# A change to a kernel

A Trainium2 kernel in raw Bass. Each change is traced through the code before it is run; then its result is given, and at the end why.

## The inputs

From the reference program:

~~~python
D_MODEL = 1024
BATCH = 1
SEQ = 512
DEPTH = 1
GRID_W = 64
CTX_LEN = 256
D_MIX = D_MODEL
GLA_WIDTH = D_MIX // 2
POOL_WIDTH = D_MIX - GLA_WIDTH
GLA_HEADS = 4
GLA_DV = GLA_WIDTH // GLA_HEADS
GLA_DK = GLA_DV // 2
GLA_QK = GLA_HEADS * GLA_DK
GATE_RANK = 16
GATE_NORMALIZER = 16.0
GLA_CHUNK = 64
POOL_GROUPS = 4
POOL_GC = POOL_WIDTH // POOL_GROUPS
POOL_WINDOWS = (2, 4, 8, 16)
N_EXPERTS = 32
TOP_K = 4
D_FF = D_MODEL
SWIGLU_LIMIT = 7.0
SWIGLU_ALPHA = 1.702
EXPERT_BLOCK = 128
N_MOD = 6
EPS = 1e-6
D_IN = 2 * GLA_QK + 2 * GLA_WIDTH + 2 * GATE_RANK + POOL_WIDTH
SPLIT_POINTS = (GLA_QK, 2 * GLA_QK, 2 * GLA_QK + GLA_WIDTH, 2 * GLA_QK + 2 * GLA_WIDTH,
                2 * GLA_QK + 2 * GLA_WIDTH + GATE_RANK, 2 * GLA_QK + 2 * GLA_WIDTH + 2 * GATE_RANK)
CHUNK = 64
D_MIX_2 = D_MODEL
N_GROUPS = 4
GW = D_MIX_2 // N_GROUPS
HEAD_DIM = 64
N_HEADS_GROUP = GW // HEAD_DIM
ATTN_LEFT_CHUNKS = 8
N_BAND = ATTN_LEFT_CHUNKS + 1
REL_CLIP = 256
NEG_INF = -1e30
def setup_inputs(seed=0):
    out = dict(first_inputs(seed))
    for name, value in second_inputs(seed + 1).items():
        if name != "x":
            out[name + "_2"] = value
    return out
def setup_inputs(seed=0):
    import zlib
    import numpy as np
    out = dict(_drawn_inputs(seed))
    spreads = {}
    factors = {'norm_mix_w': 3.553,
     'gla_norm_w': 6.421,
     'b_router': 20.713,
     'b_gu': 33.716,
     'b_down': 39.03,
     'attn_rel_bias_2': 2.909,
     'rwkv_w2_2': 4.448,
     'rwkv_a0_2': 2.799,
     'rwkv_ln_b_2': 5.35,
     'lru_ba_2': 64.0,
     'lru_bx_2': 41.637,
     'norm_mlp_w': 8.0}
    for name, (base, spread) in spreads.items():
        noise = np.random.default_rng([zlib.crc32(name.encode()), seed]).standard_normal(out[name].shape)
        drawn = base * np.exp(spread * noise) if base else spread * noise
        out[name] = __import__('jax').numpy.asarray(drawn.astype(out[name].dtype))
    for name, factor in factors.items():
        out[name] = (out[name] * factor).astype(out[name].dtype)
    return out
~~~

## The kernel

This version passes the check below. Parts that the changes do not touch are left out, as marked.

~~~python
from contextlib import ExitStack
import numpy as np
import concourse.bass as bass
from concourse import mybir
F32 = mybir.dt.float32
I32 = mybir.dt.int32
U32 = mybir.dt.uint32
BF16 = mybir.dt.bfloat16
ALU = mybir.AluOpType
ACT = mybir.ActivationFunctionType
AX_X = mybir.AxisListType.X
P = 128
D = 1024
KD = D // P
T = 512
# ... lines 16 to 29 left out
            ("rwkv_ln_w_2", 2), ("rwkv_ln_b_2", 2), ("lru_conv_w_2", 8), ("lru_conv_b_2", 2),
            ("lru_ba_2", 2), ("lru_bx_2", 2), ("lru_lambda_2", 2)]
NVEC = 0
for _name, _rows in VEC_LIST:
    VEC[_name] = NVEC
    NVEC += _rows
# ... lines 36 to 42 stand in the diff
    def __init__(self, nc, top, k, a):
        self.buf = k.W
        self.jobs = []
        self.first = {}
        def add(name, views, words):
            self.first[name] = len(self.jobs)
# ... lines 49 to 51 left out
            return [v[:, :, c:c + n] for c, n in groups], [(KD, n) for c, n in groups]
        add("in2", *cols(a["w_in_2"], W_IN2))
        add("out2", *cols(a["w_out_2"], [(0, 512), (512, 512)]))
        add("mlp1", *cols(a["mlp_w1_2"], [(i * 512, 512) for i in range(8)]))
        w2 = a["mlp_w2_2"][0].rearrange("(b c k p) n -> c p b k n", b=2, k=2, p=P)
        add("mlp2", [w2[s % DOWN_CHUNKS] for s in range(2 * DOWN_CHUNKS)], [(4, 1024)] * (2 * DOWN_CHUNKS))
# ... lines 58 to 66 stand in the diff
    def tile(self, n):
        kk, w = self.jobs[n][1]
        s = self.slot[n]
        return self.buf[:, s * SLOT:s * SLOT + kk * w].rearrange("p (k n) -> p k n", k=kk)
    def load(self, sp, lo, hi):
        for n in range(lo, hi):
            before = [m for m in range(n) if self.slot[m] == self.slot[n]]
            if before:
                sp.wait_ge(self.used, before[-1] + 1)
            if n < self.first["mlp2"]:
                sp.dma_start(self.tile(n), self.jobs[n][0]).then_inc(self.loaded[self.slot[n]], 16)
            else:
                for b in range(2):
                    sp.dma_start(self.blocks(n)[:, b], self.jobs[n][0][:, b]).then_inc(self.loaded[self.slot[n]], 16)
    def blocks(self, n):
        return self.tile(n).rearrange("p (b k) n -> p b k n", b=2)
    def wait(self, pe, n):
        loads = sum(1 if m < self.first["mlp2"] else 2 for m in range(n + 1) if self.slot[m] == self.slot[n])
        pe.wait_ge(self.loaded[self.slot[n]], 16 * loads)
# ... lines 86 to 107 left out
def scratch(k, slot, offset, *dims):
    lo = slot * SLOT + offset
    v = k.W[:, lo:lo + int(np.prod(dims))]
    if len(dims) == 1:
        return v
    names = "abcd"[:len(dims)]
    return v.rearrange(f"p ({' '.join(names)}) -> p {' '.join(names)}", **dict(zip(names, dims)))
# ... lines 115 to 121 left out
def phase_first(nc, k, a, moe, ex):
    ps = k.ps
    with ExitStack() as st:
        sem = lambda n: k.semaphore(n)
        sb = lambda n, s, d=F32: st.enter_context(nc.sbuf_tensor(n, s, d))
        slot = [scratch(k, s, 0, KD, 512) for s in range(3)] + [scratch(k, 3, 2048, KD, 512)]
        w_pool_in, w_r = scratch(k, 4, 2048, KD, 512), moe.parts[:, 1024:1280].rearrange("p (k n) -> p k n", k=KD)
        w_v = [scratch(k, 5, 2048, 4, 512), k.gate_rows[:].rearrange("p a n -> p (a n)").rearrange("p (k n) -> p k n", k=4)]
        flat_h = k.h[:].rearrange("p a b -> p (a b)")
        ctx = scratch(k, 3, 0, NT - TT, D)
        xt = [k.h[:, i, :] for i in range(TT)] + [ctx[:, i, :] for i in range(NT - TT)]
        v, qT = flat_h[:, 0:NT * 512].rearrange("p (i n) -> p i n", i=NT), flat_h[:, NT * 512:NT * 512 + 2 * T].rearrange("p (m n) -> p m n", m=2)
        cum, el = scratch(k, 3, 0, 4, TC), scratch(k, 3, 3072, 4, TC)
        em, ei = scratch(k, 4, 2048, 4, T), scratch(k, 5, 0, 4, T)
        gate_tok = scratch(k, 5, 2048, TT, 512)
        hT_flat = k.high[:, 3 * CHUNK:6 * CHUNK]
        hT = hT_flat.rearrange("p (k t) -> p k t", k=KD)
        mixT = hT_flat[:, 0:KD * T].rearrange("p (k t) -> p k t", k=KD)
        tmp = hT_flat[:, KD * T:KD * T + 1024].rearrange("p (s n) -> p s n", s=2)
        xT = hT_flat[:, KD * T + 1024:KD * T + 2048].rearrange("p (k t) -> p k t", k=KD)
        S, S_ctx = k.turned[:, :].rearrange("p (n q c) -> p n q c", n=XCH, q=4), k.high[:, 0:1024].rearrange("p (s q c) -> p s q c", s=2, q=4)
# ... lines 143 to 171 left out
        br, base, shw, before = sb("b_router_sb", [P, E_]), sb("logit_base", [P, E_]), sb("shift_w", [P, E_]), sb("M_before", [P, 2, E_])
# ... lines 173 to 189 left out
        mm, rowd, picked, turn, cold, halfd = (sem(n) for n in ("ada_mm", "ada_rows", "pick_ready", "ada_turn", "ada_cols", "mod_half"))
# ... lines 191 to 195 left out
        o, osq, osum, oroot, mixed, mtr, mev = (sem(n) for n in ("o", "o_sq", "o_sum", "o_root", "mixed", "mix_turn", "mix_ev"))
# ... lines 197 to 228 left out
        def _(sp):
            def load(s, src):
                sp.dma_start(slot[s], src).then_inc(slot_in[s], 16)
# ... lines 232 to 241 left out
            sp.wait_ge(mm, 1)
            load(0, w_ada(4))
            sp.wait_ge(mm, 2)
# ... lines 245 to 247 left out
            sp.wait_ge(mm, 3)
            load(2, w_cols(a["w_in"], *W_IN["g"]))
            for t in range(5, 9):
                sp.wait_ge(mm, t)
                load(0, w_ada(t))
            spare = 2 * E_ * SUB
            fills = (MAX_SUBS * SUB - spare) // P
            for i in range(fills):
                sp.dma_start(k.y[spare + i * P:spare + (i + 1) * P, :], a["const_zero"].to_broadcast([P, D])).then_inc(zero_out, 16)
# ... lines 257 to 261 left out
            for t in range(9, 12):
                sp.wait_ge(mm, t)
# ... lines 264 to 268 left out
            sp.wait_ge(mm, 12)
# ... lines 270 to 291 left out
            sp.wait_ge(mixed, TT)
# ... lines 293 to 316 left out
        def _(act):
# ... lines 318 to 336 left out
            for i in range(NT):
                for h in range(2):
                    act.wait_ge(x_turn, 2 * i + h + 1)
                    act.activation(hT[:, 4 * h:4 * h + 4, tile(i)], ps[2 * (i % 2) + h][:].rearrange("p (q t) -> p q t", q=4), ACT.Copy).then_inc(x_out, 1)
# ... lines 341 to 353 left out
            def evict(j, dst, scale=1.0):
                act.wait_ge(pj, j + 1)
                act.activation(dst, ps[j % 2][:, 0:jobs[j][2]], ACT.Copy, scale=scale).then_inc(ev_a, 1)
            def keep_kd(n):
                i = STATE_TILES[n]
                act.wait_ge(tr, n + 1)
                act.activation(el[:, :, tile(i)], ps[4 + n % 2][:].rearrange("p (q c) -> p q c", q=4), ACT.Copy).then_inc(kdone, 1)
# ... lines 361 to 386 left out
            def turned(i):
                act.wait_ge(mtr, i + 1)
                act.activation(mixT[:, 0:4, tile(i)], ps[2 + i % 2][:].rearrange("p (h t) -> p h t", h=4), ACT.Copy).then_inc(mev, 1)
# ... lines 390 to 406 left out
            def strip(i):
                act.wait_ge(rrt, i + 1)
                act.activation(strips[:, i % 2].rearrange("p q k c -> p k q c"), k.h[:, i, :].rearrange("p (k q c) -> p k q c", q=4, c=SUB), ACT.Copy, scale=r_rt[:, i:i + 1]).then_inc(stripped, 1)
            def keep_x(i):
# ... lines 411 to 413 left out
                act.activation(xT[:, 0:4, :], ps[2][:].rearrange("p (k t) -> p k t", k=4), ACT.Copy).then_inc(xev_a, 1)
# ... lines 415 to 419 left out
            act.activation(moe.bias, bias, ACT.Copy).then_inc(rounded, 1)
# ... lines 421 to 424 left out
            act.activation(moe.bias[32:64, :], bias[32:64, :], ACT.Copy).then_inc(rounded, 1)
            act.activation(moe.bias[64:96, :], bias[64:96, :], ACT.Copy).then_inc(rounded, 1)
            keep_x(1)
            act.wait_ge(rest, 2)
            act.activation(moe.bias[64:96, :], bias[64:96, :], ACT.Copy).then_inc(rounded, 1)
# ... lines 430 to 483 left out
        def _(pe):
            def ada(t):
# ... lines 486 to 493 left out
                last.then_inc(mm, 1)
            def spread(t):
# ... lines 496 to 500 left out
                bank = spread_bank(t)
# ... lines 502 to 506 left out
                else:
                    pe.transpose(bank[:, 0:P], modr[:, t % 2, :], k.ident[:]).then_inc(turn, 1)
# ... lines 509 to 516 left out
            def project(j, lo=0, hi=KD):
                lhs, rhs, n = jobs[j]
# ... lines 519 to 566 left out
            def outputs(i):
                pe.wait_ge(summed, 2 * i + 2)
                if i >= 2:
                    pe.wait_ge(mixed, i - 1)
                if i == 1:
                    pe.wait_ge(masked, 2 * TT)
                bank = ps[o_bank(i):o_bank(i) + 2]
# ... lines 574 to 583 left out
            def turn_mix(i):
                pe.wait_ge(mixed, i + 1)
# ... lines 586 to 596 left out
            def out(i, half, lo=0, hi=KD):
                if lo == 0:
# ... lines 599 to 601 left out
                    elif i == 1:
                        pe.wait_ge(mixed, 3)
# ... lines 604 to 621 left out
            def score(i):
                pe.wait_ge(xev_a, i + 1)
                pe.wait_ge(xev_v, i + 1)
                if i == 0:
                    pe.wait_ge(mixed, TT)
# ... lines 627 to 751 left out
            pe.wait_ge(mixed, TT)
# ... lines 753 to 780 left out
        def _(dve):
            link = linker(dve, vch)
            def row(t):
                dve.wait_ge(mm, t + 1)
# ... lines 785 to 787 left out
            def col(t):
                which, half = ADA_COLUMNS[t] // 2, ADA_COLUMNS[t] % 2
                dve.wait_ge(turn, t + 1)
                if gate(t):
                    dve.wait_ge(bg_in, 16 * (t - 7))
                    i, c = {2: 0, 5: 1}[which], slice(half * 512, half * 512 + 512)
                    dve.tensor_tensor(k.gate_rows[:, i, c], spread_bank(t)[:], bg, ALU.add).then_inc(cold, 1)
# ... lines 795 to 806 left out
            def modulate(half):
                dve.wait_ge(halfd, half + 1)
                dve.wait_ge(x_out, 2 * NT)
                for kk in range(4 * half, 4 * half + 4):
                    for c, (lo, n) in enumerate(((0, T), (T, CTX))):
                        dve.tensor_scalar(hT[:, kk, lo:lo + n], hT[:, kk, lo:lo + n], k.modc[:, 1, kk, c:c + 1], k.modc[:, 0, kk, c:c + 1], ALU.mult, ALU.add).then_inc(modx, 1)
# ... lines 813 to 1066 left out
def constants():
# ... lines 1068 to 1074 left out
    for q in range(4):
        wd = 2 << q
        lo, hi = wd // 2, wd - 1 - wd // 2
# ... lines 1078 to 1100 left out
        k.W = gsb("W", [P, SLOTS * SLOT])
        k.ps = [top.enter_context(nc.psum_tensor(f"ps{i}", [P, 512], F32)) for i in range(8)]
# ... lines 1103 to 1105 left out
        k.gate_rows = gsb("gate_rows", [P, 2, D])
# ... lines 1107 to 1133 left out
E_ = 32
TOPK = 4
SUB = 32
MAX_SUBS = 128
# ... lines 1138 to 1144 left out
class Experts:
# ... lines 1146 to 1153 left out
    def load(self, sp, n):
        e, c = n // CHUNKS, n % CHUNKS
        if c < GU_CHUNKS:
            sp.dma_start(self.view(n).rearrange("p s n -> p (s n)"), self.gu[e, c]).then_inc(self.landed[n % MOE_SLOTS], 16)
        else:
            sp.dma_start(self.view(n).rearrange("p s n -> p (s n)"), self.down[e, c - GU_CHUNKS]).then_inc(self.landed[n % MOE_SLOTS], 16)
    def wait(self, pe, n):
        pe.wait_ge(self.landed[n % MOE_SLOTS], 16 * (n // MOE_SLOTS + 1))
def phase_moe(nc, k, a, w, m, ex):
    ps = k.ps
    with ExitStack() as st:
        sem = lambda n: k.semaphore(n)
        sb = lambda n, s, d=F32: st.enter_context(nc.sbuf_tensor(n, s, d))
# ... lines 1167 to 1169 left out
        gate, sig, up, hid = (sb(n, [P, 256]) for n in ("gate", "sig", "up", "hidden"))
        hT = sb("hidden_turned", [P, KD, SUB])
# ... lines 1172 to 1181 left out
        LAST = E_ - 1
# ... lines 1183 to 1221 left out
        def _(pe):
# ... lines 1223 to 1272 left out
            def down_pair(e, u):
                pe.wait_ge(y_ready, u + 1)
                sel = m.sel[:, e * SUB:(e + 1) * SUB]
                for rows, bank, ready in ((hT, down_bank, 1), (hT_2, down_bank_2, 2)):
                    pe.wait_ge(h_ready, u + ready)
                    for kk in range(KD):
                        n = e * CHUNKS + GU_CHUNKS + kk // 2
                        if ready == 1 and kk % 2 == 0:
                            ex.wait(pe, n)
# ... lines 1282 to 1289 left out
            for e in range(E_):
                lo = pe.value_load(m.table[0:1, e:e + 1], min_val=2 * e, max_val=MAX_SUBS - 2)
                hi = pe.value_load(m.table[0:1, e + 1:e + 2], min_val=2 * e + 2, max_val=MAX_SUBS - 2)
# ... lines 1293 to 1308 left out
        def _(act):
# ... lines 1310 to 1328 left out
            first = act.value_load(m.table[0:1, LAST:LAST + 1], min_val=2 * LAST, max_val=MAX_SUBS - 2)
# ... lines 1330 to 1340 left out
        def _(dve):
# ... lines 1342 to 1352 left out
            for j in range(4):
                r = slice(SUB * j, SUB * (j + 1))
                dve.tensor_copy(g4[r, :], k.gate_rows[r, 1, 256 * j:256 * (j + 1)]).then_inc(g4_ready, 1)
            dve.wait_ge(g4_ready, 4)
            def sub_block(u, after):
# ... lines 1358 to 1366 left out
                dve.tensor_tensor(hid[:].rearrange("p (c k x) -> p c x k", c=4, k=2), by_row(up), by_row(sig), ALU.mult).then_inc(hid_ready, 1)
# ... lines 1368 to 1371 left out
                dve.transpose(hT[:].rearrange("p k t -> p (k t)"), hid[:]).then_inc(h_ready, 1)
# ... lines 1373 to 1376 left out
            def hidden(first, u, bank, turned):
                dve.wait_ge(gu_done, u + 1)
                dve.tensor_scalar(gate[:], bank[:, 0:256], SWIGLU_LIMIT, None, ALU.min).then_inc(gated, 1)
                dve.tensor_scalar(up[:], bank[:, 256:512], SWIGLU_LIMIT, -SWIGLU_LIMIT, ALU.min, ALU.max).then_inc(upd, 1)
# ... lines 1381 to 1385 left out
                dve.tensor_tensor(hid[:].rearrange("p (c k x) -> p c x k", c=4, k=2), by_row(up), by_row(sig), ALU.mult).then_inc(hid_ready, 1)
                dve.wait_ge(hid_ready, u + 1)
                dve.wait_ge(y_ready, first + 1)
                dve.transpose(turned[:].rearrange("p k t -> p (k t)"), hid[:]).then_inc(h_ready, 1)
# ... lines 1390 to 1405 left out
            first = dve.value_load(m.table[0:1, LAST:LAST + 1], min_val=2 * LAST, max_val=MAX_SUBS - 2)
# ... lines 1407 to 1418 left out
def phase_combine(nc, k, a, w, m, hT):
    ps = k.ps
    with ExitStack() as st:
        sem = lambda n: k.semaphore(n)
        sb = lambda n, s, d=F32: st.enter_context(nc.sbuf_tensor(n, s, d))
# ... lines 1424 to 1430 left out
        added, gain, vch, sq, means, sd, rec, diags, tr, ev_a, ev_v, kept = (sem(n) for n in (
# ... lines 1432 to 1494 left out
        def _(act):
# ... lines 1496 to 1510 left out
            def keep(i):
                act.wait_ge(rec, i + 1)
                act.activation(k.h[:, i, :], gained[:, i, :], ACT.Copy, scale=root[:, i, 0:1]).then_inc(kept, 1)
# ... lines 1514 to 1524 left out
            act.wait_ge(kept, TT)
# ... lines 1526 to 1534 left out
class Mix:
    def __init__(self, nc, k, stack, mixT, hT):
        sb = lambda n, s, d=F32: stack.enter_context(nc.sbuf_tensor(n, s, d))
        self.r, self.k, self.v, self.qb, self.fb, self.gb, self.xd, self.gd = (
            sb("b_" + name, [P, 2, T])[:] for name in ("r", "k", "v", "qb", "fb", "gb", "xd", "gd"))
        self.lo = sb("b_lo", [P, T])[:]
# ... lines 1541 to 1545 left out
        W = lambda slot, i: scratch(k, slot, 1024 * i, 2, T)
# ... lines 1547 to 1554 left out
        self.conv, self.gr, self.gi, self.t3, self.t1, self.t2 = M[0], M[1], M[2], M[3], G[0], G[1]
        self.d, self.lw, self.c, self.e3, self.e4, self.a = Y[0], X[1], X[2], X[3], Y[1], X[0]
        self.kk, self.kksq, self.norm, self.be, self.bon = self.xd, M[1], M[0], M[0], Y[0]
# ... lines 1558 to 1574 left out
        self.Ark, self.vt, self.S = pairs(self.gd), tokens(self.fb), states(self.qb)
# ... lines 1576 to 1580 left out
def phase_mix_first(nc, k, a, w, hT, x):
    ps = k.ps
    L = w.first["in2"]
# ... lines 1584 to 1603 left out
    with ExitStack() as st:
        sem = lambda n: k.semaphore(n)
        sb = lambda n, s, d=F32: st.enter_context(nc.sbuf_tensor(n, s, d))
# ... lines 1607 to 1614 left out
        wz, lw_in, lam, convd, lmm, gates, tq, th, ge, geth, sqd = (sem(n) for n in (
            "lru_wz", "lru_w_in", "lru_lam", "lru_conv", "lru_mm", "lru_gates", "lru_tq", "lru_th", "lru_ge", "lru_geth", "lru_sq"))
        lru_done = sem("lru_done")
        lomix, lod, mm, lwd, ad, gd, sq, nmm, nsd, bon, bmm, cc, ee = (sem(n) for n in (
# ... lines 1619 to 1655 left out
        def _(pe):
            def project(lo, hi):
                for j in range(lo, hi):
                    n, lhs, rhs, nn, dst = jobs[j]
                    w.wait(pe, n)
# ... lines 1661 to 1699 left out
            for q, r in enumerate((slice(0, 32), slice(32, 64))):
                for m in range(2):
                    pe.matmul(ps[4 + 2 * q + m][:], wl[r, m * P:(m + 1) * P], x.lo[r, :], start=True, stop=True).then_inc(mm, 1)
            project(R + 1, K_ + 1)
            pe.wait_ge(lwd, 2)
            for m in range(2):
                pe.matmul(ps[4 + m][:], wl[64:P, m * P:(m + 1) * P], x.lo[64:P, :], start=True, stop=True).then_inc(mm, 1)
# ... lines 1707 to 1739 left out
        def _(act):
            def evict(lo, hi):
                for j in range(lo, hi):
                    n, lhs, rhs, nn, dst = jobs[j]
                    act.wait_ge(pj, j + 1)
                    act.activation(dst, ps[j % 4][:, 0:nn], ACT.Copy).then_inc(ev, 1)
# ... lines 1746 to 1760 left out
            act.activation(x.lo[64:P, :], x.lo[64:P, :], ACT.Sigmoid).then_inc(lod, 1)
            act.activation(x.lo[0:32, :], x.lo[0:32, :], ACT.Tanh).then_inc(lod, 1)
            evict(GD1, R)
            act.wait_ge(tq, 2)
            act.activation(x.t1, x.gr, ACT.Tanh, scale=0.5).then_inc(th, 1)
# ... lines 1766 to 1768 left out
            act.activation(x.t2, x.t1, ACT.Sqrt).then_inc(sqd, 1)
            evict(R, R + 1)
            for m in range(2):
                act.wait_ge(mm, m + 1)
                act.activation(x.lw[:, m, :], ps[4 + m][:], ACT.Sigmoid, bias=V("rwkv_w0_2", m)).then_inc(lwd, 1)
            for m in range(2):
                act.wait_ge(mm, m + 3)
# ... lines 1776 to 1778 left out
            for m in range(2):
                act.wait_ge(mm, m + 5)
                act.activation(x.g[:, m, :], ps[4 + m][:], ACT.Copy).then_inc(gd, 1)
# ... lines 1782 to 1829 left out
        def _(dve):
            link = linker(dve, vch)
            def mix(t, n, mu, ready):
                dve.wait_ge(ev, ready)
                d = x.d
                if n == 1:
                    link(dve.tensor_tensor(d[:, 0, 1:T], t[:, 0:T - 1], t[:, 1:T], ALU.subtract))
                    link(dve.tensor_scalar(d[:, 0, 0:1], t[:, 0:1], -1.0, None, ALU.mult))
                    dve.scalar_tensor_tensor(out=t, in0=d[:, 0, :], scalar=V("rwkv_mu_2", mu), in1=t, op0=ALU.mult, op1=ALU.add).then_inc(lomix, 1)
                    return
                link(dve.tensor_tensor(d[:, :, 1:T], t[:, :, 0:T - 1], t[:, :, 1:T], ALU.subtract))
                link(dve.tensor_scalar(d[:, :, 0:1], t[:, :, 0:1], -1.0, None, ALU.mult))
                for m in range(n):
                    link(dve.scalar_tensor_tensor(out=t[:, m, :], in0=d[:, m, :], scalar=V("rwkv_mu_2", mu + m), in1=t[:, m, :], op0=ALU.mult, op1=ALU.add))
# ... lines 1844 to 1884 left out
            dve.wait_ge(sqd, 1)
# ... lines 1886 to 1907 left out
            dve.tensor_tensor(x.lw, x.c, x.lw, ALU.subtract).then_inc(cc, 1)
            cv = flat(x.c).rearrange("p (n c) -> p n c", c=CH)
            dve.tensor_tensor(flat(x.e4).rearrange("p (n c) -> p n c", c=CH), cv[:, :, CH - 1:CH].to_broadcast([P, 2 * XCH, CH]), cv, ALU.subtract).then_inc(cc, 1)
# ... lines 1911 to 1946 left out
            dve.scalar_tensor_tensor(out=x.lf, in0=x.fb, scalar=0.0, in1=x.C, op0=ALU.min, op1=ALU.subtract).then_inc(lfd, 1)
# ... lines 1948 to 1952 left out
            def first_halves(j):
# ... lines 1954 to 1958 left out
                dve.tensor_tensor(v[:, :, 0, :], cv[:, :, 0, s - 1:s].to_broadcast([P, T // s, s]), cv[:, :, 0, :], ALU.subtract).then_inc(ends, 1)
# ... lines 1960 to 1986 left out
            dve.tensor_tensor(flat(x.E[0]).rearrange("p (n c) -> p n c", c=CH), cv[:, :, CH - 1:CH].to_broadcast([P, 2 * XCH, CH]), cv, ALU.subtract).then_inc(ends, 1)
# ... lines 1988 to 1995 left out
def phase_mix_second(nc, k, a, w, x, hT, room):
    ps = k.ps
    LV = 6
    O2 = w.first["out2"]
    with ExitStack() as st:
        sem = lambda n: k.semaphore(n)
        sb = lambda n, s, d=F32: st.enter_context(nc.sbuf_tensor(n, s, d))
        masks = sb("solve_masks", [P, LV, CH])
        t1 = sb("rw_t1", [P, 2, 2, 64])
# ... lines 2005 to 2011 left out
        o, yc, yd, mean, cen, sqd, var, vard, root = (sem(n) for n in ("y_mm", "y_copy", "y_d", "y_mean", "y_cen", "y_sq", "y_var", "y_vard", "y_root"))
# ... lines 2013 to 2016 left out
        out2 = Out2(nc, k, a, w, st, x.mixT, hT, room)
        block = st.enter_context(nc.Block())
        V = lambda name, j=0: k.vec[:, VEC[name] + j:VEC[name] + j + 1]
        products = ((x.be, x.al, x.LT, 0), (x.ka, x.al, x.Lak, 0), (x.be, x.rh, x.Arb, 1), (x.ka, x.rh, x.Ark, 1))
        half = lambda t, f: t[:, 2 * f:2 * f + 2, :, :].rearrange("p i h c -> p (i h) c")
        cols = lambda n: ps[n][:].rearrange("p (q c) -> p q c", c=CH)
        by_bank = lambda n: ps[n][:].rearrange("p (m i t) -> p m i t", m=2, i=TT)
        lower, upper = slice(0, 64), slice(64, P)
# ... lines 2025 to 2029 left out
        def _(sp):
# ... lines 2031 to 2033 left out
                    sp.wait_ge(trd, 2 * TT)
                src = bass.AP(tensor=x.ext_d.tensor, offset=h * 640, ap=[[1, P], [1, T]])
                sp.dma_start(x.bias[h], src).then_inc(b_in[h], 16)
            sp.wait_ge(mnd, XCH - 1)
            w.load(sp, O2 + 1, O2 + 2)
            sp.wait_ge(aev, 2)
# ... lines 2040 to 2046 stand in the diff
            pool.memset(x.S[:, 0, :, :], 0.0).then_inc(szero, 1)
            pool.wait_ge(c_in, 16)
            pool.wait_ge(prd, 2)
            for l in range(LV):
                for f in range(2):
                    if l >= 2:
# ... lines 2053 to 2057 left out
        def _(pe):
            def pairs(q):
                lhs, rhs, _, _ = products[q]
                if q >= 2:
                    pe.wait_ge(prd, 2 * (q - 1))
                for n in range(XCH):
                    c, t = n % 2, slice(n * CH, (n + 1) * CH)
                    for m in range(2):
                        col = ((n // 2) * 2 + m) * CH
                        for par in range(2):
                            r = halfs[par]
                            last = pe.matmul(ps[4 + 2 * (q % 2) + par][64 * c:64 * c + 64, col:col + CH], lhs[r, m, t], rhs[r, m, t], start=True, stop=True)
# ... lines 2070 to 2079 left out
            def quads(bank, f, lhs, rhs):
                for q in range(8):
                    i, h = 2 * f + q // 4, q % 4
                    for r in halfs:
                        last = pe.matmul(ps[bank][r, q * CH:(q + 1) * CH], lhs(r, i, h), rhs(r, i, h), start=True, stop=True)
# ... lines 2085 to 2206 left out
            for n in range(XCH - 1):
                r, i = halfs[n % 2], n // 2
                bank, at = chunk_cols(n)
# ... lines 2210 to 2256 left out
            w.wait(pe, O2)
# ... lines 2258 to 2260 left out
            for m in range(2):
                pe.wait_ge(sqd, m + 1)
                pe.matmul(ps[6 + m][:], x.ones64[:], x.ysq[:, m, :], start=True, stop=True).then_inc(var, 1)
            w.wait(pe, O2 + 1)
# ... lines 2265 to 2270 left out
        def _(act):
            def keep_z(l):
                for f in range(2):
                    act.wait_ge(z, 2 * l + f + 1)
                    act.activation(half(x.Z, f), cols(4 + f), ACT.Copy).then_inc(zd, 1)
# ... lines 2276 to 2279 left out
            def keep_p(j):
# ... lines 2281 to 2284 left out
                act.activation(x.pt[j % 2][:, 0:n], ps[2][:, 0:n], ACT.Copy).then_inc(ptd, 1)
            def step(j):
# ... lines 2287 to 2290 left out
                if j in (8, 16):
                    m = j // 8 - 1
                    act.wait_ge(pv, j)
                    act.activation(x.mixT[:, m, :], ps[3][:], ACT.Copy).then_inc(aev, 1)
            for i in range(TT):
                act.wait_ge(tr, 2 * i + 1)
                bank = ps[2 * (i % 2)]
                act.activation(x.vt[:, i, :], bank[:, 0:256], ACT.Copy)
                act.activation(x.RHS[:, i, :, 0:64], bank[:, 256:512].rearrange("p (h c) -> p h c", h=4), ACT.Copy).then_inc(trd, 1)
                act.wait_ge(tr, 2 * i + 2)
                bank = ps[2 * (i % 2) + 1]
                act.activation(x.Bt[:, i, :], bank[:, 0:256], ACT.Copy)
                act.activation(x.Kt[:, i, :], bank[:, 256:512], ACT.Copy).then_inc(trd, 1)
            for f in range(2):
                act.wait_ge(ktr, f + 1)
                act.activation(x.kdt[:, 2 * f:2 * f + 2, :].rearrange("p i c -> p (i c)"), ps[f][:], ACT.Copy).then_inc(ktd, 1)
            for f in range(2):
                act.wait_ge(rv, f + 1)
                act.activation(half(x.RHS, f)[:, :, 64:P], ps[2 + f][:].rearrange("p (q c) -> p q c", c=64), ACT.Copy).then_inc(rvd, 1)
            keep_z(1)
            for c in range(2):
                act.wait_ge(ho, c + 1)
                act.activation(by_chunk(x.osum)[:, c], by_bank(2 + c), ACT.Copy).then_inc(hc, 1)
# ... lines 2314 to 2329 left out
            for i in range(TT):
                act.wait_ge(pq, i + 1)
                act.activation(x.PQ[:, i, :, :].rearrange("p h c -> p (h c)"), ps[4 + i][:], ACT.Copy).then_inc(pqd, 1)
            step(6)
            for n in range(XCH - 1):
                act.wait_ge(mn, min(n | 2, XCH - 2) + 1)
                bank, at = chunk_cols(n)
                act.activation(x.MT[:, n, :, :].rearrange("p m c -> p (m c)"), bank[:, at:at + P], ACT.Copy)
                act.activation(x.N[:, n, :, :].rearrange("p m c -> p (m c)"), bank[:, at + P:at + 2 * P], ACT.Copy).then_inc(mnd, 1)
            for j in range(7, 15):
                step(j)
            for c in range(2):
                act.wait_ge(o, c + 1)
                act.activation(by_chunk(x.y)[:, c], by_bank(4 + c), ACT.Copy).then_inc(yc, 1)
            step(15)
            step(16)
            for m in range(2):
                act.wait_ge(cen, m + 1)
                act.activation(x.ysq[:, m, :], x.y[:, m, :], ACT.Square).then_inc(sqd, 1)
# ... lines 2349 to 2352 left out
        def _(dve):
# ... lines 2354 to 2448 left out
            for n in range(XCH - 1):
                if n >= 1:
                    dve.wait_ge(sd, n)
                for m in range(2):
                    dve.scalar_tensor_tensor(out=t1[:, n % 2, m, :], in0=x.S[:, n, m, :], scalar=x.Wc[:, m, n:n + 1], in1=x.N[:, n, m, :], op0=ALU.mult, op1=ALU.add).then_inc(tdd, 1)
                dve.wait_ge(tdd, 2 * n + 2)
                dve.wait_ge(smm, n + 1)
                dve.tensor_tensor(x.S[:, n + 1, :, :], t1[:, n % 2, :, :], ps[6 + n % 2][:, 0:P].rearrange("p (m c) -> p m c", m=2), ALU.add).then_inc(sd, 1)
# ... lines 2457 to 2461 left out
            for m in range(2):
                dve.wait_ge(mean, m + 1)
                dve.tensor_tensor(x.y[:, m, :], x.y[:, m, :], ps[4 + m][:], ALU.subtract).then_inc(cen, 1)
# ... lines 2465 to 2475 left out
class PostNorm:
    def __init__(self, nc, k, st, tag, wrow, room):
        sem = lambda n: k.semaphore(n + tag)
        sb = lambda n, s, d=F32: st.enter_context(nc.sbuf_tensor(n + tag, s, d))
        self.k, self.wrow = k, wrow
        self.w, self.tmp, self.junk = room
# ... lines 2482 to 2485 left out
    def scalar(self, act, i, mm):
        for s in range(2):
            act.wait_ge(mm, 2 * i + s + 1)
# ... lines 2489 to 2492 left out
    def vector(self, dve, i):
# ... lines 2494 to 2500 left out
        for s in range(2):
            if i:
                dve.wait_ge(self.done, 2 * i + s - 1)
            dve.scalar_tensor_tensor(out=self.tmp[:, s, :], in0=self.k.ps[2 * i + s][:], scalar=self.rt[:, i:i + 1], in1=self.w[:, s, :], op0=ALU.mult, op1=ALU.mult).then_inc(self.vch, 1)
        for s in range(2):
            cols = slice(s * 512, s * 512 + 512)
            dve.wait_ge(self.vch, 3 * i + 2 + s)
            dve.tensor_tensor(self.k.h[:, i, cols], self.k.h[:, i, cols], self.tmp[:, s, :], ALU.add).then_inc(self.done, 1)
class Out2:
    EARLY = (2, 3, 6, 7, 0, 1)
    LATE = (4, 5)
    def __init__(self, nc, k, a, w, st, mixT, hT, room):
        sem = lambda n: k.semaphore(n)
        sb = lambda n, s, d=F32: st.enter_context(nc.sbuf_tensor(n, s, d))
        self.k, self.w, self.mixT, self.hT = k, w, mixT, hT
        self.xn, self.junk, post_room = room
        self.mm = sem("o2_mm")
# ... lines 2518 to 2520 left out
        self.post = PostNorm(nc, k, st, "_mix", a["norm_mix_post_2"][0], post_room)
    def product(self, pe, i, half, kk, start, stop):
        return pe.matmul(self.k.ps[2 * i + half][:], self.mixT[:, kk, i * P:(i + 1) * P], self.w.tile(self.w.first["out2"] + half)[:, kk, :], start=start, stop=stop)
    def begin(self, pe, i, half):
        for kk in self.EARLY:
            self.product(pe, i, half, kk, kk == self.EARLY[0], False)
# ... lines 2527 to 2532 left out
    def tensor(self, pe):
        for i in range(TT):
            for half in range(2):
                if i >= 2:
                    self.begin(pe, i, half)
                for kk in self.LATE:
                    last = self.product(pe, i, half, kk, False, kk == self.LATE[-1])
                last.then_inc(self.mm, 1)
                if i == TT - 1:
                    pe.wait_ge(self.mm, 2 * i + half + 1)
# ... lines 2543 to 2547 left out
    def scalar(self, act):
        for i in range(TT):
            self.post.scalar(act, i, self.mm)
# ... lines 2551 to 2568 left out
                dve.tensor_scalar(self.xn[i % 2][:, s * 512:(s + 1) * 512], self.k.h[:, i, s * 512:(s + 1) * 512], self.rt[:, i:i + 1], None, ALU.mult).then_inc(self.xnd, 1)
            for s in range(2):
                dve.wait_ge(self.tr, 2 * i + s + 1)
                gain = self.k.vec[:, VR + 4 * s:VR + 4 * s + 4].rearrange("p (q o) -> p q o", o=1).to_broadcast([P, 4, P])
                dve.tensor_tensor(self.hT[:, 4 * s:4 * s + 4, i * P:(i + 1) * P], self.k.ps[2 * i + s][:].rearrange("p (q t) -> p q t", q=4), gain, ALU.mult).then_inc(self.ev, 1)
        dve.wait_ge(self.ev, 2 * TT)
# ... lines 2575 to 2613 stand in the diff
    STEPS = 2 * DOWN_CHUNKS
    FIRST = (1, 2, 5, 6, 7, 3, 4)
    LAST = (1, 2, 6, 5, 3, 7, 4)
    FORMED = {5: 2, 6: 4, 7: 6, 3: 7, 4: 8}
    BANK = ({1: 0, 2: 1, 3: 2, 4: 3, 5: 4, 6: 5, 7: 6}, {1: 7, 2: 0, 5: 1, 6: 5, 7: 2, 3: 4, 4: 6})
# ... lines 2619 to 2625 stand in the diff
        gain = hT[:, 0:2, :]
        tmp, junk = hT[:, 2:4, :], hT[:, 4, :]
        u2, ms, rt = sb("down_u2", [P, 512]), sb("down_ms", [P, TT, 2]), sb("down_rt", [P, TT])
        formed, done, copied, mixd, out_done, gain_in = (sem(n) for n in ("down_formed", "down_done", "down_p1", "down_mixed", "out_done", "post_gain_in"))
        sq, summed, root, recd, scaled, added = (sem(n) for n in ("post_sq", "post_sum", "post_root", "post_rec", "post_scaled", "post_added"))
        block = st.enter_context(nc.Block())
        tile = lambda i: slice(i * P, (i + 1) * P)
# ... lines 2633 to 2635 left out
        def left(s):
            i, c = divmod(s, DOWN_CHUNKS)
            lo, hi = slice(2 * c, 2 * c + 2), slice(16 + 2 * c, 18 + 2 * c)
            return hid[:, lo, tile(i)], hid[:, hi, tile(i)], hid[:, lo, tile(i + 2)], hid[:, hi, tile(i + 2)]
        def right(s):
            b = w.blocks(L + s)
            return b[:, 0, :, 0:512], b[:, 0, :, 512:1024], b[:, 1, :, 0:512], b[:, 1, :, 512:1024]
        def factors(s, p):
            a11, a12, a21, a22 = left(s)
            b11, b12, b21, b22 = right(s)
            s1, s2, s4 = (S_[:, s % 2, f] for f in range(3))
            t1, t2, t4 = (T_[:, s % 2, f] for f in range(3))
            return {1: (a11, b11), 2: (a12, b21), 3: (s4, b22), 4: (a22, t4), 5: (s1, t1), 6: (s2, t2), 7: (a21, b12)}[p]
        @block.tensor
        def _(pe):
            for s in range(STEPS):
                i, c = divmod(s, DOWN_CHUNKS)
                w.wait(pe, L + s)
                for p in LAST if c == DOWN_CHUNKS - 1 else FIRST:
# ... lines 2655 to 2661 left out
                    lhs, rhs = factors(s, p)
                    for q in range(2):
                        last = pe.matmul(ps[BANK[i][p]][:], lhs[:, q, :], rhs[:, q, :], start=c == 0 and q == 0, stop=c == DOWN_CHUNKS - 1 and q == 1)
                    if c == DOWN_CHUNKS - 1:
                        last.then_inc(done, 1)
                if c == DOWN_CHUNKS - 1:
                    pe.wait_ge(done, 7 * (i + 1))
                    pe.sem_inc(w.used, 1)
                else:
                    last.then_inc(w.used, 1)
# ... lines 2672 to 2678 stand in the diff
                    sp.dma_start(out[0, tile(TILES[o]), s * 512:(s + 1) * 512], k.h[:, TILES[o], s * 512:(s + 1) * 512]).then_inc(out_done, 16)
            sp.wait_ge(out_done, 32 * TT)
        @block.scalar
        def _(act):
            def keep_p1(i):
                act.wait_ge(done, 7 * i + 1)
                if i:
                    act.wait_ge(added, 4)
                act.activation(C[:, 3, :], ps[BANK[i][1]][:], ACT.Copy).then_inc(copied, 1)
# ... lines 2688 to 2699 left out
        def _(dve):
            def forms(s):
                a11, a12, a21, a22 = left(s)
                b11, b12, b21, b22 = right(s)
                s1, s2, s4 = (S_[:, s % 2, f] for f in range(3))
                t1, t2, t4 = (T_[:, s % 2, f] for f in range(3))
                if s >= 2:
                    dve.wait_ge(w.used, L + s - 1)
                dve.tensor_tensor(s1, a21, a22, ALU.add).then_inc(formed, 1)
                w.wait(dve, L + s)
                dve.tensor_tensor(t1, b12, b11, ALU.subtract).then_inc(formed, 1)
                dve.wait_ge(formed, 8 * s + 1)
                dve.tensor_tensor(s2, s1, a11, ALU.subtract).then_inc(formed, 1)
                dve.wait_ge(formed, 8 * s + 2)
                dve.tensor_tensor(t2, b22, t1, ALU.subtract).then_inc(formed, 1)
                dve.tensor_tensor(a21, a11, a21, ALU.subtract).then_inc(formed, 1)
                dve.tensor_tensor(b12, b22, b12, ALU.subtract).then_inc(formed, 1)
                dve.wait_ge(formed, 8 * s + 3)
                dve.tensor_tensor(s4, a12, s2, ALU.subtract).then_inc(formed, 1)
                dve.wait_ge(formed, 8 * s + 4)
                dve.tensor_tensor(t4, b21, t2, ALU.subtract).then_inc(formed, 1)
            def mix(i, n, out_, in_, bank):
                dve.tensor_tensor(out_, in_, ps[BANK[i][bank]][:], ALU.add).then_inc(mixd, 1)
                dve.wait_ge(mixd, 7 * i + n)
            def upper(i):
                dve.wait_ge(copied, i + 1)
                dve.wait_ge(done, 7 * i + 2)
                mix(i, 1, C[:, 0, :], C[:, 3, :], 2)
                dve.wait_ge(done, 7 * i + 3)
                mix(i, 2, u2[:], C[:, 3, :], 6)
                dve.wait_ge(done, 7 * i + 4)
                mix(i, 3, C[:, 1, :], u2[:], 5)
                dve.wait_ge(done, 7 * i + 5)
                mix(i, 4, C[:, 1, :], C[:, 1, :], 3)
            def lower(i):
                dve.wait_ge(done, 7 * i + 6)
                mix(i, 5, C[:, 2, :], u2[:], 7)
                mix(i, 6, C[:, 3, :], C[:, 2, :], 5)
                dve.wait_ge(done, 7 * i + 7)
                mix(i, 7, C[:, 2, :], C[:, 2, :], 4)
            def post(o):
# ... lines 2741 to 2747 left out
                for n, s in enumerate(HALVES[o % 2]):
                    if o:
                        dve.wait_ge(added, 2 * o + n - 1)
                    dve.scalar_tensor_tensor(out=tmp[:, n, :], in0=C[:, 2 * (o % 2) + s, :], scalar=rt[:, o:o + 1], in1=gain[:, s, :], op0=ALU.mult, op1=ALU.mult).then_inc(scaled, 1)
                for n, s in enumerate(HALVES[o % 2]):
                    cols = slice(s * 512, s * 512 + 512)
                    dve.wait_ge(scaled, 2 * o + n + 1)
                    dve.tensor_tensor(k.h[:, TILES[o], cols], k.h[:, TILES[o], cols], tmp[:, n, :], ALU.add).then_inc(added, 1)
# ... lines 2756 to 2763 left out
            for s in range(DOWN_CHUNKS + 3, STEPS):
# ... lines 2765 to 2770 left out
def second_block(nc, k, a, w, hT, out):
    with ExitStack() as s0:
        with ExitStack() as s1:
            mixT = s1.enter_context(nc.sbuf_tensor("mixT_2", [P, KD, T], F32))
# ... lines 2775 to 2778 left out
        with ExitStack() as s1:
            hid = s1.enter_context(nc.sbuf_tensor("hid", [P, 32, T], F32))
# ... lines 2781 to 2803 left out
~~~

## The check

Each version is built for the chip and then run in the instruction-level simulator with its race detector on. The run must end, and the outputs must be finite and agree with the reference within bounds. A version can fail by a data race, a semaphore race, a deadlock, NaN or inf, wrong values, a read of memory that it has not written, or a refusal by the build. The simulator fills memory that was never written with NaN and refuses most reads of bytes that still belong to an earlier tile.

## Change 1, to the kernel above

~~~diff
--- before.py
+++ after.py
@@ -36,7 +36,7 @@
 SLOTS = 6
 SLOT = 4096
 DOWN_CHUNKS = 8
-DOWN_SLOTS = (4, 5, 0, 1)
+MLP_SLOTS = (2, 3, 4, 5)
 W_IN = {"qk": (0, 512), "v": (512, 512), "g": (1024, 512), "r": (1536, 32), "pool": (1568, 512)}
 W_IN2 = [(2560, 512), (3072, 128), (2048, 512), (1536, 512), (1024, 512), (512, 512), (0, 512)]
 class Weights:
@@ -58,9 +58,9 @@
         def home(n):
             if n < self.first["out2"]:
                 return (n + 1) % SLOTS
-            if n < self.first["mlp2"]:
-                return (n - self.first["out2"]) % SLOTS
-            return DOWN_SLOTS[(n - self.first["mlp2"]) % len(DOWN_SLOTS)]
+            if n < self.first["mlp1"]:
+                return n - self.first["out2"]
+            return MLP_SLOTS[(n - self.first["mlp1"]) % len(MLP_SLOTS)]
         self.slot = [home(n) for n in range(len(self.jobs))]
         self.loaded = [top.enter_context(nc.semaphore(f"weights_loaded_{s}")) for s in range(SLOTS)]
         self.used = top.enter_context(nc.semaphore("weights_used"))
@@ -2040,7 +2040,7 @@
             sp.wait_ge(hfin, 2)
             sp.wait_ge(yd, 2)
             out2.post.sync(sp)
-            w.load(sp, w.first["mlp1"], w.first["mlp1"] + SLOTS)
+            w.load(sp, w.first["mlp1"], w.first["mlp1"] + len(MLP_SLOTS))
         @block.gpsimd
         def _(pool):
             pool.memset(x.hg_S[:, 0, :, :], 0.0).then_inc(szero, 1)
@@ -2575,39 +2575,113 @@
 def phase_mlp_up(nc, k, a, w, hT, hid):
     ps = k.ps
     L = w.first["mlp1"]
+    UNITS = 16
+    ORDER = (1, 2, 5, 6, 7, 3, 4)
+    SUMS = ("c11", "u2", "c12a", "u3", "c22", "c12", "c21")
+    BLOCKS = ("c11", "c22", "c12", "c21")
     with ExitStack() as st:
         sem = lambda n: k.semaphore(n)
-        tmp = st.enter_context(nc.sbuf_tensor("relu_tmp", [P, 2, 512], F32))
-        mm, rl, sqd = sem("up_mm"), sem("relu"), sem("relu_sq")
+        sb = lambda n, s, d=F32: st.enter_context(nc.sbuf_tensor(n, s, d))
+        t1, t2, t4 = scratch(k, 0, 3072, 4, 256), scratch(k, 1, 3072, 4, 256), sb("up_t4", [P, 4, 256])[:]
+        U = k.gate_rows[:].rearrange("p b (c t) -> p b c t", c=4)
+        product, kept, mixed, sqd, sform, tform = (sem(n) for n in ("up_product", "up_kept", "up_mixed", "up_squared", "up_sform", "up_tform"))
         block = st.enter_context(nc.Block())
+        lo, hi = slice(0, 256), slice(256, 512)
+        b11, b12, b21, b22 = hT[:, 0:4, lo], hT[:, 0:4, hi], hT[:, 4:8, lo], hT[:, 4:8, hi]
+        def left(j):
+            v = w.tile(L + j)
+            return v[:, 0:4, lo], v[:, 4:8, lo], v[:, 0:4, hi], v[:, 4:8, hi]
+        def sums(j):
+            return (scratch(k, j % 2, 1024 * f, 4, 256) for f in range(3))
+        def bank(n, p):
+            i = ORDER.index(p)
+            return ps[4 * (n % 2) + i // 2][:, (lo, hi)[i % 2]]
+        at_product = lambda n, p: 7 * n + ORDER.index(p) + 1
+        at_sum = lambda n, what: 7 * n + SUMS.index(what) + 1
+        at_block = lambda n, what: 4 * n + BLOCKS.index(what) + 1
         @block.sync
         def _(sp):
-            w.load(sp, L + SLOTS, L + 8 + len(DOWN_SLOTS))
+            w.load(sp, L + len(MLP_SLOTS), L + 8 + len(MLP_SLOTS))
         @block.tensor
         def _(pe):
-            for j in range(32):
-                n = L + j // 4
-                w.wait(pe, n)
-                if j >= 8:
-                    pe.wait_ge(rl, j - 7)
-                for kk in range(KD):
-                    last = pe.matmul(ps[j % 8][:], w.tile(n)[:, kk, (j % 4) * P:(j % 4 + 1) * P], hT[:, kk, :], start=kk == 0, stop=kk == KD - 1)
-                last.then_inc(mm, 1)
-                if j % 4 == 3:
-                    pe.wait_ge(mm, j + 1)
+            for n in range(UNITS):
+                j, q = n // 2, slice((n % 2) * P, (n % 2 + 1) * P)
+                a11, a12, a21, a22 = left(j)
+                s1, s2, s4 = sums(j)
+                factors = {1: (a11, b11), 2: (a12, b21), 3: (s4, b22), 4: (a22, t4), 5: (s1, t1), 6: (s2, t2), 7: (a21, b12)}
+                if n % 2 == 0:
+                    w.wait(pe, L + j)
+                if n >= 2:
+                    pe.wait_ge(mixed, at_sum(n - 2, "c21"))
+                for p in ORDER:
+                    if n == 0 and p >= 4:
+                        pe.wait_ge(tform, {5: 1, 6: 2, 7: 3, 4: 4}[p])
+                    if n % 2 == 0 and p in (5, 6, 7, 3):
+                        pe.wait_ge(sform, 4 * j + {5: 1, 6: 2, 7: 3, 3: 4}[p])
+                    lhs, rhs = factors[p]
+                    for kk in range(4):
+                        last = pe.matmul(bank(n, p), lhs[:, kk, q], rhs[:, kk, :], start=kk == 0, stop=kk == 3)
+                    last.then_inc(product, 1)
+                if n % 2 == 1:
+                    pe.wait_ge(product, 7 * n + 7)
                     pe.sem_inc(w.used, 1)
         @block.scalar
         def _(act):
-            for j in range(32):
-                act.wait_ge(mm, j + 1)
-                if j >= 2:
-                    act.wait_ge(sqd, j - 1)
-                act.activation(tmp[:, j % 2, :], ps[j % 8][:], ACT.Relu).then_inc(rl, 1)
+            for n in range(UNITS):
+                act.wait_ge(product, at_product(n, 1))
+                if n >= 2:
+                    act.wait_ge(sqd, at_block(n - 2, "c21"))
+                act.activation(U[:, n % 2, 0, :], bank(n, 1), ACT.Copy).then_inc(kept, 1)
         @block.vector
         def _(dve):
-            for j in range(32):
-                dve.wait_ge(rl, j + 1)
-                dve.tensor_tensor(hid[:, j, :], tmp[:, j % 2, :], tmp[:, j % 2, :], ALU.mult).then_inc(sqd, 1)
+            def mix(n, what, out_, in_, p):
+                dve.wait_ge(product, at_product(n, p))
+                dve.tensor_tensor(out_, in_, bank(n, p), ALU.add).then_inc(mixed, 1)
+            def squared(n, what, u, group, half):
+                dve.wait_ge(mixed, at_sum(n, what))
+                dve.scalar_tensor_tensor(out=hid[:, 4 * (n // 2) + n % 2 + group, half], in0=u, scalar=0.0, in1=u, op0=ALU.max, op1=ALU.mult).then_inc(sqd, 1)
+            def forms_1(j):
+                a11, a12, a21, a22 = left(j)
+                s1, s2, s4 = sums(j)
+                w.wait(dve, L + j)
+                if j >= 2:
+                    dve.wait_ge(product, 7 * (2 * j - 2))
+                dve.tensor_tensor(s1, a21, a22, ALU.add).then_inc(sform, 1)
+                dve.wait_ge(sform, 4 * j + 1)
+                dve.tensor_tensor(s2, s1, a11, ALU.subtract).then_inc(sform, 1)
+            def forms_2(j):
+                a11, a12, a21, a22 = left(j)
+                s1, s2, s4 = sums(j)
+                dve.tensor_tensor(a21, a11, a21, ALU.subtract).then_inc(sform, 1)
+                dve.wait_ge(sform, 4 * j + 2)
+                dve.tensor_tensor(s4, a12, s2, ALU.subtract).then_inc(sform, 1)
+            dve.tensor_tensor(t1, b12, b11, ALU.subtract).then_inc(tform, 1)
+            forms_1(0)
+            dve.wait_ge(tform, 1)
+            dve.tensor_tensor(t2, b22, t1, ALU.subtract).then_inc(tform, 1)
+            dve.tensor_tensor(b12, b22, b12, ALU.subtract).then_inc(tform, 1)
+            forms_2(0)
+            dve.wait_ge(tform, 2)
+            dve.tensor_tensor(t4, b21, t2, ALU.subtract).then_inc(tform, 1)
+            for n in range(UNITS):
+                j = n // 2
+                u, c11, c12, c22 = (U[:, n % 2, c, :] for c in range(4))
+                dve.wait_ge(kept, n + 1)
+                mix(n, "c11", c11, u, 2)
+                squared(n, "c11", c11, 0, lo)
+                if j < 7:
+                    (forms_1, forms_2)[n % 2](j + 1)
+                mix(n, "u2", u, u, 6)
+                dve.wait_ge(mixed, at_sum(n, "u2"))
+                mix(n, "c12a", c12, u, 5)
+                mix(n, "u3", u, u, 7)
+                dve.wait_ge(mixed, at_sum(n, "u3"))
+                mix(n, "c22", c22, u, 5)
+                squared(n, "c22", c22, 2, hi)
+                mix(n, "c12", c12, c12, 3)
+                squared(n, "c12", c12, 0, hi)
+                mix(n, "c21", u, u, 4)
+                squared(n, "c21", u, 2, lo)
 def phase_mlp_down(nc, k, a, w, hid, hT, out):
     ps = k.ps
     L = w.first["mlp2"]
@@ -2619,7 +2693,7 @@
     with ExitStack() as st:
         sem = lambda n: k.semaphore(n)
         sb = lambda n, s, d=F32: st.enter_context(nc.sbuf_tensor(n, s, d))
-        spare = k.W[:, 2 * SLOT:4 * SLOT]
+        spare = k.W[:, 0:2 * SLOT]
         T_ = spare[:, 0:6 * 1024].rearrange("p (z f k n) -> p z f k n", z=2, f=3, k=2)
         C = spare[:, 6 * 1024:8 * 1024].rearrange("p (c n) -> p c n", c=4)
         S_ = hT[:, 5:8, :].rearrange("p a t -> p (a t)").rearrange("p (z f k t) -> p z f k t", z=2, f=3, k=2)
@@ -2672,7 +2746,7 @@
         @block.sync
         def _(sp):
             sp.dma_start(gain.rearrange("p a b -> p (a b)"), a["norm_mlp_post_2"][0].rearrange("(o d) -> o d", o=1).to_broadcast([P, D])).then_inc(gain_in, 16)
-            w.load(sp, L + len(DOWN_SLOTS), L + STEPS)
+            w.load(sp, L + len(MLP_SLOTS), L + STEPS)
             for o in range(TT):
                 for n, s in enumerate(HALVES[o % 2]):
                     sp.wait_ge(added, 2 * o + n + 1)
~~~

### Trace

1. The hunks in order.
 - `DOWN_SLOTS` becomes `MLP_SLOTS = (2, 3, 4, 5)`.
 - `home` sends mlp1 and mlp2 jobs round those four slots and out2 to slots 0 and 1.
 - The prefetch in the second mix phase drops from 6 mlp1 jobs to 4.
 - `phase_mlp_up` becomes 16 units of seven products. It adds `t1`, `t2`, `t4`, sums in slots 0 and 1, `U` over `k.gate_rows`, half banks of `ps`, and semaphores `product`, `kept`, `mixed`, `sqd`, `sform`, `tform`.
 - `phase_mlp_down` takes `spare` from slots 0 and 1, and its load range starts at L + 4.

2. Job numbers: in2 has 7 jobs (0 to 6), out2 is 7 and 8, mlp1 is 9 to 16, mlp2 is 17 to 32. The new homes are out2 in 0 and 1; 9 to 12 in 2, 3, 4, 5; 13 to 16 in the same; 17 in 2, and so on. Jobs 9 to 12 had slots 2 to 5 before as well, so their early load sees the same slots. Job 13 waits `used` >= 10, which is met when job 9 is released. Job 17 waits for `used` >= 14. `wait` for job 13 counts jobs 1, 9 and 13 in slot 2, so 48; for job 17 it adds two half loads, 80. These agree with `load`.

3. Do the scratch areas overlap loads? Sums take offsets 0 to 3071 of slot j % 2, and `t1` and `t2` take 3072 to 4095 of slots 0 and 1. No mlp job lives there, and out2's weights belong to the preceding phase's block. In the down phase `T_` takes 6144 words and `C` 2048, together 8192 = 2 * SLOT, clear of slots 2 to 5. `U` splits 1024 words into 4 by 256, exactly `gate_rows`' width. `t4` is 4 KiB per partition, the size of the removed `relu_tmp`.

4. Algebra: `left` gives a12 as the second k half with low features and a21 as the first k half with high features. That matches the transposed stationary operand. c11 = P1+P2, u2 = P1+P6, u3 = u2+P7, c12 = u2+P5+P3, c22 = u3+P5. Since t4 = b21 - t2 is the negated T4, c21 = u3+P4 holds. Destination rows are 4*(n//2) + n%2 plus 0 or 2, with time halves lo for c11 and c21 and hi for c12 and c22. max(u,0)*u is the old squared Relu. The values are right.

5. In-place forms: is b12 overwritten while t1 still reads it? `dve.wait_ge(tform, 1)` stands before the write. a21 is read by s1, and `forms_1` waits `sform` >= 4j+1 before `forms_2` rewrites it. The PE reads a21 for product 7 only after `sform` 4j+3, and b12 after `tform` 3. s1 to s4 of job 2 reuse slot 0 after `product` >= 14, which is the end of unit 1. The last use, job 7, waits for 84, the end of unit 11, which was the last unit of job 5. These orders close.

6. Can the loop hang? At n = 6 the DVE waits for job 13's load, which needs `used` 10, given after unit 1. The PE at unit 2 needs `mixed` 7, which the DVE reaches from unit 0's products and the early loads. The last trips, n = 14 and 15, skip the forms. No cycle appears. The `U` buffer for n = 2 is rewritten after `sqd` >= 4, which is unit 0's last square, and DVE sums inside a unit wait through `mixed` for u2, u3 and c22.

7. Banks, by `bank(n, p)`, with `ORDER = (1, 2, 5, 6, 7, 3, 4)`. For n = 0: P1 is ps[0] columns 0:256, P2 is ps[0] 256:512, P5 and P6 share ps[1], P7 and P3 share ps[2], P4 is ps[3] lo. For n = 1 the same holds with ps[4] to ps[7]. Each tensor is 512 fp32, one 2 KiB bank, so two products share a bank on all four quadrants.

8. Does `start=True` of P2 harm P1? By the Trainium skill's page "PSUM — Partial Sum Buffer" it clears written bits over the bank but leaves the data, and P1's four matmuls are all issued before it. P1's values survive. The numbers are safe.

9. Is the ACT read of P1 ordered against P2's matmuls? The PE runs `last.then_inc(product, 1)` after P1. For n = 0, `if n == 0 and p >= 4` does not apply to p = 2, and `p in (5, 6, 7, 3)` excludes it too, so the four P2 matmuls into ps[0] follow at once. ACT does `act.wait_ge(product, at_product(n, 1))`, which is `product` >= 1, and then reads `bank(n, 1)`, in ps[0]. It does not wait for product 2, and the PE does not wait for `kept`. So a TensorE write and a ScalarE read of the same bank and quadrants stand unordered, at different columns. The same PSUM page says that disjoint columns of one bank collide all the same, and that guarding must be by bank × quadrant.

10. Middle trip, n = 7: ACT waits `product` >= 50 and reads ps[4] lo while P2 goes into ps[4] hi. The `mixed` wait at the head of the unit covers only unit 5. At n = 15 ACT waits for 106 with the same pattern. Every unit repeats the pair, and no later line orders it.

11. Further pairs on the DVE: `mix(n, "u3", u, u, 7)` waits for product 5 of the unit and reads ps[2] lo, while P3, sixth in order, writes ps[2] hi. P3's only gate is `sform`. This too is unordered. The `u2` read of P6 waits for product 4, and both of ps[1]'s products are then complete, so that one closes. The c11 read of P2 waits for product 2 and `kept`, so ps[0] is quiet by then.

12. Does the surrounding code take care of this hazard? The mix phase reads with `act.wait_ge(mn, min(n | 2, XCH - 2) + 1)`, holding the read for a chunk two further on, and the old up phase gave each group a whole bank. The new loop has no such hold.

13. Weighing: slots, counts, algebra and in-place updates hold. The unordered ACT read of ps[0] against the P2 matmuls comes in the first unit, immediately after the increment, on practically every schedule. The expected first failure is a PSUM bank conflict.

Verdict before the run: it fails with a data race (chance of passing: 8 in 100).

### Result

The version failed with a data race.

~~~text
PsumBankConflict: PSUM bank conflict (core 0): Activation READ(ps0) and the earlier PE WRITE(ps0) both use PSUM bank 0, partitions 0-31, and nothing orders them: the earlier instruction is PE instruction #8649 and engine Activation is only synchronized with PE instructions through #8645.
Prior Instruction I-13820 :  PE Matmult out=[dt.float32@ps0_set+256:[[512, 128], [1, 256]]] in=[dt.float32@turned_rows_set+3584:[[4096, 128], [1, 256]], dt.float32@W_set+11776:[[24576, 128], [1, 128]]] start_tensor_calc=False stop_tensor_calc=True tile_size=(128, 128) tile_position=(0, 0)  update:S[up_product_289]++1
Current Instruction I-14337 : ACT Activation wait:S[up_product_289]>=1 out=[dt.float32@gate_rows_set:[[2048, 128], [1, 256]]] in=[dt.float32@ps0_set:[[512, 128], [1, 256]], 0, 1, 0] func=ActivationFunctionType.Copy  update:S[up_kept_290]++1
~~~

## Trying a fix

Step 9 found this fault. ACT I-14337 waits `up_product_289` >= 1 and reads `ps0` columns 0 to 255, while P2's PE I-13820, #8649, writes `ps0_set+256`; ACT is synchronized only through #8645. Step 11's `u3` read of P7 beside P3 is the same slip. Here the waits are to cover the bank's last product.

~~~diff
--- before.py
+++ after.py
@@ -2597,5 +2597,5 @@
             i = ORDER.index(p)
             return ps[4 * (n % 2) + i // 2][:, (lo, hi)[i % 2]]
-        at_product = lambda n, p: 7 * n + ORDER.index(p) + 1
+        at_product = lambda n, p: 7 * n + min(ORDER.index(p) | 1, 6) + 1
         at_sum = lambda n, what: 7 * n + SUMS.index(what) + 1
         at_block = lambda n, what: 4 * n + BLOCKS.index(what) + 1
~~~

The counts become 2, 2, 4, 4, 6, 6, 7 in `ORDER`, so ACT waits for P2 and the `u3` sum for P3. Neither product waits for a reader in its own unit: the forms P3 needs were issued a unit earlier, so no cycle arises. Other banks stay closed by `product` and `mixed`. The remaining risk is a fault hidden behind this first one, perhaps `u3` rewriting `U` after the `c12a` read without a wait between them, or the looser arithmetic bounds. Chance of passing: 84 in 100.

The patched version passed the check.

The pass confirms that the reported pair is now ordered, in simulation only, as the patched version was not run on a chip. The patch cures the fault. In effect it raises two waits, for P1 and P7. It gives up the overlap of those reads with P2 and P3. The P7 part was not tested alone. The printed lines show no other place to mend, and the hidden fault feared did not appear.

## Why change 1 failed

The Trainium skill's PSUM page decides the case: two engines are guarded per bank and quadrant, not by address. It measured colliding reads on trn2 returning mostly wrong data, with an error. A chip would be harmed where the accesses overlap in time. Before the change, each output filled a whole bank and `mm` rose after its last matmul, so ACT never read a bank still being written.

The trace in hindsight. The forecast of a data race was right. Step 9 decided it, on the layout of step 7. Steps 10 and 11 count the waits correctly (50, 106, and P7 against P3 in `ps[2]`).

One phrase in step 11 is false: "P3's only gate is `sform`". The guard is `n % 2 == 0 and p in (5, 6, 7, 3)`, so on odd units P3 has no `sform` gate, and every unit from 2 on has the `mixed` wait at its head. Neither orders P3 against the read of P7. Step 12 says that the mix phase holds a read "for a chunk two further on". With `min(n | 2, XCH - 2) + 1` that can hold only for chunks whose number lacks the bit of value 2, and the cap `XCH - 2` can shorten the hold even there.

In the patched version P7's wait is 7n+6. The pass agrees with the closings of steps 2 to 6 within the simulator.

To carry over. When a change packs two matmul outputs into one PSUM bank, check that each ScalarE or VectorE access is ordered against every matmul that writes the same quadrants of that bank, not just against its own product. Either the read waits for the other output's last matmul, or the other output's matmuls wait for the read.
